# A change to a kernel

A Trainium2 kernel in raw Bass for eight cores. Each change is traced through the code before it is run; then its result is given, and at the end why.

## The inputs

From the reference program:

~~~python
D_MODEL = 1024
BATCH = 1
SEQ = 512
DEPTH = 1
CONV_GROUPS = 8
ATTN_HEADS = 8
HEAD_DIM = D_MODEL // (CONV_GROUPS + ATTN_HEADS)
CONV_WIDTH = CONV_GROUPS * HEAD_DIM
ATTN_WIDTH = ATTN_HEADS * HEAD_DIM
MIX_WIDTH = CONV_WIDTH + ATTN_WIDTH
IN_WIDTH = 3 * CONV_WIDTH + 3 * ATTN_WIDTH
CONV_K = 3
MOBA_BLOCK = 256
MOBA_TOPK = 3
ATTN_Q_CHUNK = 64
PEER_HEADS = 8
PEER_NKEYS = 128
PEER_N_EXPERTS = PEER_NKEYS * PEER_NKEYS
PEER_DKEY = 256
PEER_TOPK = 16
PEER_TOKEN_CHUNK = 128
NORM_EPS = 1e-6
NEG_INF = -1e30
kernel_name = "hybrid_conv_moba_peer_block"
_drawn_inputs = setup_inputs
def setup_inputs(seed: int = 0) -> dict:
    key = jax.random.key(seed)
    ks = jax.random.split(key, 16)
    D = D_MODEL
    def nrm(k, shape, scale):
        return jax.random.normal(k, shape, jnp.float32) * scale
    return {
        "x": nrm(ks[0], (BATCH, SEQ, D), 1.0),
        "c": nrm(ks[1], (BATCH, D), 1.0),
        "ada_w": nrm(ks[2], (DEPTH, D, 6 * D), 0.5 * D ** -0.5),
        "ada_b": nrm(ks[3], (DEPTH, 6 * D), 0.02),
        "mix_pre_gain": 1.0 + nrm(ks[4], (DEPTH, D), 0.02),
        "mix_post_gain": 1.0 + nrm(ks[5], (DEPTH, D), 0.02),
        "w_in": nrm(ks[6], (DEPTH, D, IN_WIDTH), D ** -0.5),
        "conv_w": nrm(ks[7], (DEPTH, CONV_K, CONV_WIDTH), CONV_K ** -0.5),
        "group_gain": 1.0 + nrm(ks[8], (DEPTH, MIX_WIDTH), 0.02),
        "w_out": nrm(ks[9], (DEPTH, MIX_WIDTH, D), MIX_WIDTH ** -0.5),
        "ffn_pre_gain": 1.0 + nrm(ks[10], (DEPTH, D), 0.02),
        "ffn_post_gain": 1.0 + nrm(ks[11], (DEPTH, D), 0.02),
        "peer_wq": nrm(ks[12], (DEPTH, D, PEER_HEADS * PEER_DKEY), D ** -0.5),
        "peer_keys": nrm(ks[13], (DEPTH, PEER_HEADS, 2, PEER_NKEYS, PEER_DKEY // 2), (PEER_DKEY // 2) ** -0.5),
        "peer_u": nrm(ks[14], (DEPTH, PEER_N_EXPERTS, D), D ** -0.5),
        "peer_v": nrm(ks[15], (DEPTH, PEER_N_EXPERTS, D), D ** -0.5),
    }
def setup_inputs(seed=0):
    import zlib
    import numpy as np
    out = dict(_drawn_inputs(seed))
    spreads = {}
    factors = {}
    for name, (base, spread) in spreads.items():
        noise = np.random.default_rng([zlib.crc32(name.encode()), seed]).standard_normal(out[name].shape)
        drawn = base * np.exp(spread * noise) if base else spread * noise
        out[name] = __import__('jax').numpy.asarray(drawn.astype(out[name].dtype))
    for name, factor in factors.items():
        out[name] = (out[name] * factor).astype(out[name].dtype)
    return out
~~~

## The kernel

This version passes the check below. Parts that the changes do not touch are left out, as marked.

~~~python
from contextlib import ExitStack
import numpy as np
import concourse.bass as bass
from concourse import mybir
from concourse.alu_op_type import AluOpType as ALU
ACT = mybir.ActivationFunctionType
F32 = mybir.dt.float32
F16 = mybir.dt.float16
BF16 = mybir.dt.bfloat16
U32 = mybir.dt.uint32
AX = mybir.AxisListType
CORES = 8
P = 128
D = 1024
T = 512
OWN = T // CORES
HALO = 2
KC = D // P
TT = T // P
BANK = 512
HD = 64
HEADS = 8
PAIRS = HEADS // 2
CONV = 512
HALF = D // 2
GROUPS = D // HD
PH = 8
PG = PH // 2
NK = 128
K16 = 16
EPS = 1e-6
NEG = -1e30
LOG_EXP_TABLES = 6
W_SCALE = 256.0
PG1, PG1P, PGG, PG2, PG2P, PB, PC, PL, NPAR = 0, 8, 16, 24, 32, 40, 88, 96, 97
SH1, SC1, GT1, SH2, SC2, GT2 = (8 * j for j in range(6))
SLOT = 2048
STREAM = ([("ada", SC1), ("ada", SH1), ("k", 0), ("v", 0), ("ada", SC1 + 2), ("ada", SH1 + 2),
# ... lines 39 to 41 left out
          + [("ada", SH2 + 2 * j) for j in range(4)] + [("wout", j) for j in (0, 2, 1, 3)]
          + [("wq", j) for j in (0, 4, 1, 5, 2, 6, 3, 7)] + [("ada", GT2 + 2 * j) for j in range(4)])
WIN_COL = {"gb": 0, "gc": 512, "hx": 1024, "q": 1536, "k": 2048, "v": 2560}
SLOT_AT = {s: n for n, s in enumerate(STREAM)}
RING = 12
ADA_SEEN = list(np.cumsum([2 * (kind == "ada") for kind, _ in STREAM]))
W_SEEN = list(np.cumsum([kind != "ada" for kind, _ in STREAM]))
RELEASED = [0, 1, 4, 5, 6, 7, 2, 3, 10, 11, 16, 17, 18, 19, 8, 21, 9, 22, 23, 12, 13, 24, 14, 15, 20, 28, 25, 29, 30,
            26, 27, 31] + list(range(32, len(STREAM)))
SLOT_OF, TURN_OF = list(range(RING)), [1] * RING
for n in range(RING, len(STREAM)):
    SLOT_OF.append(SLOT_OF[RELEASED[n - RING]])
    TURN_OF.append(TURN_OF[RELEASED[n - RING]] + 1)
LAST_USE = RELEASED[len(STREAM) - RING:]
BLOCKS = PG * K16
BATCH = 2
BATCHES = BLOCKS // BATCH
W_BUFS = 8 // BATCH
SPLIT = BLOCKS - BATCH
PQ_COLS = (slice(0, 2 * P), slice(2 * P, 4 * P), slice(4 * P, 8 * P))
PQ_HEADS = ((0,), (1,), (2, 3))
class Chain:
    def __init__(self, eng, sem):
        self.eng, self.sem, self.n = eng, sem, 0
    def mark(self, ins):
        self.n += 1
        ins.then_inc(self.sem, 1)
        return self.n
    def settle(self, n=None):
        self.eng.wait_ge(self.sem, self.n if n is None else n)
    def link(self, ins):
        self.mark(ins)
        self.settle()
def build(nc, xT, par, conv_row, mask_row, keys, stream, uv, out):
    with ExitStack() as ctx:
        def sb(name, shape, dt=F32):
            return ctx.enter_context(nc.sbuf_tensor(name, shape, dt))
        def sem(name):
            return ctx.enter_context(nc.semaphore(name))
        psum = ctx.enter_context(nc.psum_tensor("psum", [P, 8 * BANK], F32))
        def bank(b, n=1):
            return psum[:, BANK * b:BANK * (b + n)]
        ring = sb("ring", [P, RING, SLOT])
        hT = sb("hT", [P, KC, T])
# ... lines 86 to 89 left out
        rows = sb("rows", [P, 4, HALF])
        x_sb = sb("x_sb", [P, HALF])
        h2 = sb("h2", [P, HALF])
        tmp = sb("tmp", [P, HALF])
        silu_col = sb("silu_col", [P, KC])
        silu_c = sb("silu_c", [P, D])
        keys_sb = sb("keys_sb", [P, 2 * PH, NK])
        par_sb = sb("par_sb", [P, NPAR])
        mod = sb("mod", [P, 48])
# ... lines 99 to 103 left out
        ident = sb("ident", [P, P])
# ... lines 105 to 119 left out
        norm = sb("norm", [P, 3])
# ... lines 121 to 161 left out
        s_ada = sem("mod_column_ready")
        s_mod = sem("mod_ready")
# ... lines 164 to 199 left out
        s_row = sem("row_spread")
        s_rowev = sem("row_ready")
        s_half = sem("half_sums_ready")
        s_whole = sem("token_sums_ready")
        s_nrstd = sem("token_rstd_ready")
# ... lines 205 to 214 left out
        s_idx = sem("row_indices_ready")
        s_gate = sem("gate_exp_ready")
        s_gath = [sem(f"block_in{j}") for j in range(RING)]
        s_vrow = [sem(f"last_v_in{j}") for j in range(BATCH)]
        s_hidx = sem("half_row_indices_ready")
        s_dot = sem("dot_ready")
        s_gelu = sem("gelu_ready")
        s_wd = sem("weights_ready")
        s_vacc = sem("v_row_added")
        s_fin = sem("out_ready")
        s_out = sem("out_stored")
        s_dve = sem("dve_chain")
        s_act = sem("act_chain")
        s_pool = sem("pool_chain")
        def landed(eng, kind, j):
            n = SLOT_AT[(kind, j)]
            eng.wait_ge(s_slot[SLOT_OF[n]], 16 * TURN_OF[n])
            return ring[:, SLOT_OF[n], :]
        def low_part(w):
            return w[:, 0:SLOT // 2].bitcast(F16)
        def block(n):
            return ring[:, SLOT_OF[LAST_USE[n % RING]], :]
        def u_rows(eng, n):
            eng.wait_ge(s_gath[n % RING], 16 * (n // RING + 1))
            return block(n)[:, 0:D]
        def v_rows(eng, n):
            if n >= SPLIT:
                eng.wait_ge(s_vrow[n - SPLIT], 16)
            else:
                eng.wait_ge(s_gath[n % RING], 16 * (n // RING + 1))
            return block(n)[:, D:2 * D]
        KEY_BANK, VALUE_BANK, ATT_BANK, PROB_BANK = (4, 5, 6, 7), (0, 1, 2, 3), (0, 1, 2, 3), (0, 1, 2, 3)
        SILU_BANK, TAP_BANK, OWN_BANK = 1, (3, 4, 5), 6
        STAT_BANK, GBQ_BANK, QT_BANK, GC_BANK, HX_BANK, CONV_BANK, PV_BANK = 0, 4, 5, 6, 7, 4, 5
        YT_BANK, MIX_BANK, SUM_BANK, ROW_BANK, H2T_BANK, TWIN_BANK = (6, 7), 4, 5, (0, 1, 2, 3), 6, 0
        PQ_BANK, PQT_BANK, SCORE_BANK, V_BANK, LAST_SUM_BANK = (4, 7, 3), (2, 6, 2), (5, 4, 7, 2), 6, 5
        program = ctx.enter_context(nc.Block())
        @program.sync
        def _(sp):
            for j in range(KC // 2):
                sp.dma_start(hT[:, 2 * j:2 * j + 2, :], xT[:, 2 * j:2 * j + 2, :]).then_inc(s_x[j], 16)
            for n, (kind, j) in enumerate(STREAM):
                if n >= RING:
                    last = RELEASED[n - RING]
                    if STREAM[last][0] == "ada":
                        sp.wait_ge(s_ada, int(ADA_SEEN[last]))
                    else:
                        sp.wait_ge(s_wused, int(W_SEEN[last]))
                sp.dma_start(ring[:, SLOT_OF[n], :], stream[n]).then_inc(s_slot[SLOT_OF[n]], 16)
                if (kind, j) == ("ada", GT1 + 6):
                    sp.dma_start(keys_sb[:, :, :], keys).then_inc(s_keys, 16)
            sp.wait_ge(s_fin, 1)
            sp.dma_start(out[:, 0:HALF // 2], tmp[:, 0:HALF // 2]).then_inc(s_out, 16)
            sp.wait_ge(s_out, 32)
        @program.gpsimd
        def _(pool):
            ch = Chain(pool, s_pool)
            ch.link(pool.memset(ones[:, :], 1.0))
            ch.link(pool.memset(eps_sb[:, :], EPS))
            ch.link(pool.memset(q_blk[:, :, :], 0.0))
            ch.link(pool.memset(ident[:, :], 0.0))
            ch.link(pool.affine_select(out=ident[:, :], in_=ident[:, :], compare_op=ALU.not_equal, fill=1.0,
                                       base=0, pattern=[[-1, P]], channel_multiplier=1))
            for a in range(2):
                ch.link(pool.tensor_tensor(out=twins[:, OWN * a:OWN * a + OWN], in0=ident[:, 0:OWN],
                                           in1=ident[:, OWN:P], op=ALU.add))
            ch.link(pool.tensor_copy(twins_bf[:, :], twins[:, :]))
            pool.iota(iota16[:, :], pattern=[[1, K16]], base=0, channel_multiplier=0,
                      allow_small_or_imprecise_dtypes=True).then_inc(s_const, 1)
            ch.link(pool.memset(ones_bf[:, :], 1.0))
            ch.link(pool.memset(later[:, :], 0.0))
            ch.link(pool.affine_select(out=later[:, :], in_=later[:, :], compare_op=ALU.is_ge, fill=NEG,
                                       base=0, pattern=[[-1, OWN]], channel_multiplier=1))
            pool.tensor_copy(later_bf[:, :], later[:, :]).then_inc(s_later, 1)
            for n in range(BLOCKS):
                g, k = n // K16, n % K16
                if k % 8 == 0:
                    pool.wait_ge(s_idx, 2 * g + k // 8 + 1)
                if n < RING:
                    last = LAST_USE[n]
                    if STREAM[last][0] == "ada":
                        pool.wait_ge(s_ada, int(ADA_SEEN[last]))
                    else:
                        pool.wait_ge(s_wused, int(W_SEEN[last]))
                else:
                    pool.wait_ge(s_vacc, n - RING + 1)
                if n < SPLIT:
                    pool.indirect_dma_start(out=block(n), out_offset=None, in_=uv,
                                            in_offset=bass.IndirectOffsetOnAxis(ap=row_idx[:, g, k:k + 1], axis=0)
                                            ).then_inc(s_gath[n % RING], 16)
                else:
                    if n == SPLIT:
                        pool.wait_ge(s_hidx, 1)
                    pool.indirect_dma_start(
                        out=block(n)[:, 0:D], out_offset=None, in_=uv_half,
                        in_offset=bass.IndirectOffsetOnAxis(ap=half_idx[:, 0, n - SPLIT:n - SPLIT + 1], axis=0)
                    ).then_inc(s_gath[n % RING], 16)
            for j in range(BATCH):
                pool.indirect_dma_start(
                    out=block(SPLIT + j)[:, D:2 * D], out_offset=None, in_=uv_half,
                    in_offset=bass.IndirectOffsetOnAxis(ap=half_idx[:, 1, j:j + 1], axis=0)
                ).then_inc(s_vrow[j], 16)
        @program.scalar
        def _(act):
            ch = Chain(act, s_act)
            tmp_sq = h2[:, :]
            def log_exp_tables():
                act.add_instruction(mybir.InstLoadActFuncSet(
                    name=nc.get_next_instruction_name(), engine=mybir.EngineType.Activation, ins=[], outs=[],
                    act_func_set_id=LOG_EXP_TABLES))
            def inverse_root(dst, src, width, part=slice(0, P)):
                ch.link(act.activation(dst, src, ACT.Ln, bias=eps_sb[part, :], scale=1.0 / width))
                return act.activation(dst, dst, ACT.Exp, scale=-0.5)
            act.dma_start(par_sb[:, :], par).then_inc(s_par, 16)
            act.dma_start(taps_row.rearrange("p t n -> p (t n)"), conv_row).then_inc(s_conv_in, 16)
            act.dma_start(mask_sb[:, :], mask_row).then_inc(s_mask, 16)
            act.wait_ge(s_par, 16)
            act.activation(silu_col[:, :], par_sb[:, PC:PC + KC], ACT.Silu).then_inc(s_silu, 1)
            log_exp_tables()
            for kc in range(KC):
# ... lines 335 to 349 left out
            def modulate(kc):
                act.wait_ge(s_hmod, kc // 2 + 1)
                act.wait_ge(s_h32, kc + 1)
                scaled, shift = sq[:, kc % 2, :], mod[:, SH1 + kc:SH1 + kc + 1]
                act.activation(h_hi[:, kc, :], scaled, ACT.Identity, bias=shift).then_inc(s_hhi, 1)
                act.activation(h_own[:, kc, :], scaled[:, 0:OWN + HALO], ACT.Identity, bias=shift).then_inc(s_hown, 1)
            def weight_high(kind, half):
                act.activation(w_hi[kind][:, half, :], landed(act, kind, half), ACT.Copy, scale=W_SCALE
                               ).then_inc(s_whi, 1)
# ... lines 359 to 368 left out
            act.wait_ge(s_mask, 16)
            act.activation(mask_bf[:, :], mask_sb[:, :], ACT.Copy).then_inc(s_maskbf, 1)
            act.wait_ge(s_wused, 3)
            for j in range(TT):
                act.activation(kT[:, j, :], bank(KEY_BANK[j]), ACT.Copy, scale=1.0 / W_SCALE).then_inc(s_kT, 1)
            act.wait_ge(s_wused, 4)
            for j in range(TT):
                act.activation(v_tok[:, j, :], bank(VALUE_BANK[j]), ACT.Copy, scale=1.0 / W_SCALE).then_inc(s_v, 1)
            act.wait_ge(s_wused, 8)
            act.activation(gbq_sb[OWN:P, :], bank(GBQ_BANK)[OWN:P, :], ACT.Copy, scale=HD ** -0.5).then_inc(s_gbq, 1)
            act.activation(gbq_sb[0:OWN, :], bank(GBQ_BANK)[0:OWN, :], ACT.Copy).then_inc(s_gbq, 1)
            act.wait_ge(s_qtr, 1)
            q_t = bank(QT_BANK).rearrange("p (h t) -> p h t", t=P)
            act.activation(q_blk[0:HD, :, 0:OWN], q_t[0:HD, :, OWN:P], ACT.Copy).then_inc(s_qblk, 1)
            act.activation(q_blk[HD:P, :, OWN:P], q_t[HD:P, :, OWN:P], ACT.Copy).then_inc(s_qblk, 1)
            for hp in range(PAIRS):
                act.wait_ge(s_nmax, hp + 1)
                act.activation(probs[:, hp, :], bank(ATT_BANK[hp]), ACT.Exp, bias=negmax[:, hp:hp + 1],
                               accum_out=psums[:, hp:hp + 1]).then_inc(s_exp, 1)
            act.wait_ge(s_wused, 10)
            act.activation(gc_sb[0:OWN + HALO, :], bank(GC_BANK)[0:OWN + HALO, :], ACT.Copy).then_inc(s_gc, 1)
            for hp in range(PAIRS):
                act.wait_ge(s_ptr, hp + 1)
                act.activation(probsT[:, hp, :], bank(PROB_BANK[hp]), ACT.Copy).then_inc(s_pT, 1)
            act.wait_ge(s_gss, 1)
            inverse_root(gsum[0:OWN, :], gsum[0:OWN, :], HD, slice(0, OWN)).then_inc(s_grstd, 1)
            act.wait_ge(s_pv, 1)
            act.activation(y_sq[OWN:P, :], bank(PV_BANK)[OWN:P, :], ACT.Square).then_inc(s_ya, 1)
            act.wait_ge(s_gss, 2)
            inverse_root(gsum[OWN:P, :], gsum[OWN:P, :], HD, slice(OWN, P)).then_inc(s_grstd, 1)
            def modulation_row(r):
                act.wait_ge(s_row, r + 1)
                act.activation(rows[:, r, :], bank(ROW_BANK[r]), ACT.Copy).then_inc(s_rowev, 1)
            def token_norm(r, src, sum_bank):
                act.activation(tmp_sq, src, ACT.Square, accum_out=norm[:, r:r + 1]).then_inc(s_half, 1)
                act.wait_ge(s_whole, r + 1)
                inverse_root(norm[:, r:r + 1], bank(sum_bank)[:, 0:1], D).then_inc(s_nrstd, 1)
            modulation_row(0)
            modulation_row(1)
# ... lines 408 to 414 left out
            for j, cols in enumerate(PQ_COLS):
# ... lines 416 to 418 left out
                else:
                    act.wait_ge(s_wused, 16 + 4 * j)
                act.activation(pq[:, cols], bank(PQ_BANK[j])[:, 0:n], ACT.Copy).then_inc(s_pq, 1)
                act.wait_ge(s_pqtr, j + 1)
                act.activation(pqT[:, cols], bank(PQT_BANK[j])[:, 0:n], ACT.Copy).then_inc(s_pqT, 1)
            def gate_exp(g):
                act.wait_ge(s_idx, 2 * g + 2)
                act.activation(gate[:, g, :], best_v[:, g, :], ACT.Exp, bias=neg_best[:, g:g + 1],
                               accum_out=gate_sum[:, g:g + 1]).then_inc(s_gate, 1)
            gate_exp(0)
            modulation_row(3)
            gate_exp(1)
            for b in range(BATCHES):
                g, k = b * BATCH // K16, b * BATCH % K16
                if k == 0 and 1 <= g < PG - 1:
                    gate_exp(g + 1)
                act.wait_ge(s_dot, (b + 1) * BATCH)
                act.activation(gelu[:, g, k:k + BATCH], dots[:, g, k:k + BATCH], ACT.Gelu_apprx_tanh
                               ).then_inc(s_gelu, 1)
            log_exp_tables()
            act.wait_ge(s_vacc, BLOCKS)
            token_norm(2, bank(V_BANK), LAST_SUM_BANK)
            act.wait_ge(s_fin, 2)
            act.dma_start(out[:, HALF // 2:HALF], tmp[:, HALF // 2:HALF]).then_inc(s_out, 16)
        @program.vector
        def _(dve):
            ch = Chain(dve, s_dve)
            def ada_slot(first, silu=silu_c[:, :]):
                w = landed(dve, "ada", first)
                for j in range(2):
                    col = first + j
                    dve.tensor_tensor_reduce(out=w[:, D * j:D * j + D], in0=w[:, D * j:D * j + D],
                                             in1=silu, scale=1.0, scalar=0.0, op0=ALU.mult, op1=ALU.add,
                                             accum_out=mod[:, col:col + 1]).then_inc(s_ada, 1)
            def add_bias(col, n=8):
                dve.wait_ge(s_ada, int(ADA_SEEN[SLOT_AT[("ada", col + n - 2)]]))
                return dve.tensor_tensor(mod[:, col:col + n], mod[:, col:col + n], par_sb[:, PB + col:PB + col + n],
                                         ALU.add)
            def scale_of(col, gain, n=8):
                return dve.scalar_tensor_tensor(out=mod[:, col:col + n], in0=mod[:, col:col + n], scalar=1.0,
                                                in1=par_sb[:, gain:gain + n], op0=ALU.add, op1=ALU.mult)
            def gate_of(col, gain):
                return dve.tensor_tensor(mod[:, col:col + 8], mod[:, col:col + 8], par_sb[:, gain:gain + 8], ALU.mult)
            sq_sum = h2[:, :]
            for kc in range(1, KC):
                dve.wait_ge(s_sq, kc + 1)
                if kc > 1:
                    dve.wait_ge(s_sqsum, kc - 1)
                dve.tensor_tensor(sq_sum, sq[:, 0, :] if kc == 1 else sq_sum, sq[:, kc % 2, :], ALU.add
                                  ).then_inc(s_sqsum, 1)
            def scale_h(kc):
                if kc >= 2:
                    dve.wait_ge(s_hown, kc - 1)
                    dve.wait_ge(s_hlo, kc - 1)
                dve.scalar_tensor_tensor(out=sq[:, kc % 2, :], in0=hT[:, kc, :], scalar=mod[:, SC1 + kc:SC1 + kc + 1],
                                         in1=rstd[:, :], op0=ALU.mult, op1=ALU.mult).then_inc(s_h32, 1)
            def low_of_h(kc):
                dve.wait_ge(s_hhi, kc + 1)
                dve.scalar_tensor_tensor(out=h_lo[:, kc, :], in0=sq[:, kc % 2, :],
                                         scalar=mod[:, SH1 + kc:SH1 + kc + 1], in1=h_hi[:, kc, :],
                                         op0=ALU.add, op1=ALU.subtract).then_inc(s_hlo, 1)
            def weight_low(kind, half, done):
                w = landed(dve, kind, half)
                dve.wait_ge(s_whi, 2 * half + (1 if kind == "k" else 2))
                dve.scalar_tensor_tensor(out=low_part(w), in0=w, scalar=W_SCALE, in1=w_hi[kind][:, half, :],
                                         op0=ALU.mult, op1=ALU.subtract).then_inc(done, 1)
            dve.wait_ge(s_par, 16)
            dve.wait_ge(s_spread, 1)
            for j in range(4):
# ... lines 488 to 493 left out
                ada_slot(SH1 + 2 * j, silu)
                add_bias(SH1 + 2 * j, 2).then_inc(s_hmod, 1)
                if j == 0:
                    dve.wait_ge(s_rstd, 1)
# ... lines 498 to 500 left out
                if j == 0:
                    dve.tensor_copy(silu_c[:, :], bank(SILU_BANK, 2)).then_inc(s_siluc, 1)
                low_of_h(2 * j)
                if j == 0:
# ... lines 505 to 514 left out
            ch.link(add_bias(GT1))
            gate_of(GT1, PG1P).then_inc(s_mod, 1)
            for j in range(4):
                ada_slot(SC2 + 2 * j)
            ch.link(add_bias(SC2))
            scale_of(SC2, PG2).then_inc(s_mod, 1)
            for hp in range(PAIRS):
                dve.wait_ge(s_score, hp + 1)
# ... lines 523 to 541 left out
            ada_slot(SH2 + 6)
            add_bias(SH2).then_inc(s_mod, 1)
            def transposed(a):
                dve.wait_ge(s_ytr, a + 1)
                half = slice(KC // 2 * a, KC // 2 * a + KC // 2)
                dve.tensor_tensor(yT[:, half, :], bank(YT_BANK[a])[:, 0:PAIRS * OWN].rearrange("p (k t) -> p k t", t=OWN),
                                  par_sb[:, PGG:PGG + KC][:, half].unsqueeze(2).to_broadcast([P, KC // 2, OWN]),
                                  ALU.mult).then_inc(s_yT, 1)
            dve.wait_ge(s_conv, 1)
            dve.wait_ge(s_gbq, 2)
            ch.link(dve.tensor_tensor(y[0:OWN, :], bank(CONV_BANK)[0:OWN, :], gbq_sb[0:OWN, :], ALU.mult))
            def group_sums(part):
                dve.tensor_reduce(gsum[part, :], y_sq[part, :].rearrange("p (g d) -> p g d", d=HD), AX.X, ALU.add
                                  ).then_inc(s_gss, 1)
            def group_scaled(part, src):
                dve.tensor_tensor(y[part, :].rearrange("p (g d) -> p g d", d=HD),
                                  src.rearrange("p (g d) -> p g d", d=HD),
                                  gsum[part, :].unsqueeze(2).to_broadcast([OWN, GROUPS // 2, HD]), ALU.mult
                                  ).then_inc(s_y, 1)
# ... lines 561 to 570 left out
            transposed(1)
            dve.wait_ge(s_rowev, 1)
            dve.wait_ge(s_own, 2)
            dve.wait_ge(s_half, 1)
            ch.link(dve.tensor_tensor(tmp[:, :], bank(MIX_BANK), rows[:, 0, :], ALU.mult))
            dve.wait_ge(s_nrstd, 1)
            dve.scalar_tensor_tensor(out=x_sb[:, :], in0=tmp[:, :], scalar=norm[:, 0:1], in1=x_sb[:, :],
                                     op0=ALU.mult, op1=ALU.add).then_inc(s_x1, 1)
            dve.wait_ge(s_rowev, 2)
            dve.wait_ge(s_x1, 1)
            ch.link(dve.tensor_tensor(tmp[:, :], x_sb[:, :], rows[:, 1, :], ALU.mult))
            dve.wait_ge(s_nrstd, 2)
            dve.wait_ge(s_row, 3)
            dve.scalar_tensor_tensor(out=h2[:, :], in0=tmp[:, :], scalar=norm[:, 1:2], in1=bank(ROW_BANK[2]),
                                     op0=ALU.mult, op1=ALU.add).then_inc(s_h2, 1)
            def top8(units, r):
                part = slice(8 * r, 8 * r + 8)
                def step(put, seen=None):
                    marks = []
                    for n, (vals, idx, src, left) in enumerate(units):
                        if seen is not None:
                            ch.settle(seen[n])
                        marks.append(ch.mark(put(vals, idx, left if r else src, src, left)))
                    return marks
# ... lines 595 to 601 left out
            def key_round(g, r):
                src = bank(SCORE_BANK[g])[:, 0:2 * NK]
                top8([(top_v[:, p, :], top_i[:, p, :], src[:, NK * p:NK * p + NK], work[:, p, :])
                      for p in range(2)], r)
            def add_first_scores():
                dve.tensor_copy(top_f[:, :, 0:8], top_i[:, :, 0:8])
                ch.link(dve.tensor_tensor(cand8.rearrange("p (a b) -> p a b", a=8),
                                          top_v[:, 0, 0:8].unsqueeze(2).to_broadcast([P, 8, 8]),
                                          top_v[:, 1, 0:8].unsqueeze(1).to_broadcast([P, 8, 8]), ALU.add))
            def add_scores():
                dve.tensor_copy(top_f[:, :, 8:K16], top_i[:, :, 8:K16])
                ch.link(dve.tensor_tensor(cand.rearrange("p (a b) -> p a b", a=K16),
                                          top_v[:, 0, :].unsqueeze(2).to_broadcast([P, K16, K16]),
                                          top_v[:, 1, :].unsqueeze(1).to_broadcast([P, K16, K16]), ALU.add))
            def expert_round(g, r):
                part, width, here, bits = (slice(0, 8), 8, cand8, 3) if r == 0 else (slice(8, K16), K16, cand, 4)
                top8([(best_v[:, g, :], best_p[:, :], here, cand2)], r)
                if r == 0:
                    dve.tensor_scalar(neg_best[:, g:g + 1], best_v[:, g, 0:1], -1.0, None, ALU.mult)
                dve.tensor_scalar(rank[:, 0, part], best_p[:, part], bits, None, ALU.logical_shift_right)
                ch.link(dve.tensor_scalar(rank[:, 1, part], best_p[:, part], width - 1, None, ALU.bitwise_and))
                hits = hot[:, 0:16 * width].rearrange("p (h k a) -> p h k a", h=2, a=width)
                ch.link(dve.tensor_tensor(hits, rank[:, :, part].unsqueeze(3).to_broadcast([P, 2, 8, width]),
                                          iota16[:, 0:width].unsqueeze(1).unsqueeze(1).to_broadcast([P, 2, 8, width]),
                                          ALU.is_equal))
                ch.link(dve.tensor_tensor(hits, hits, top_f[:, :, 0:width].unsqueeze(2).to_broadcast([P, 2, 8, width]),
                                          ALU.mult))
                ch.link(dve.tensor_reduce(sel[:, :, part], hits, AX.X, ALU.add))
                dve.scalar_tensor_tensor(out=row_idx[:, g, part], in0=sel[:, 0, part], scalar=float(NK),
                                         in1=sel[:, 1, part], op0=ALU.mult, op1=ALU.add).then_inc(s_idx, 1)
            def split_last_rows():
                dve.wait_ge(s_idx, 2 * PG)
                ch.link(dve.tensor_copy(half_f[:, :], row_idx[:, PG - 1, K16 - BATCH:K16]))
                dve.tensor_scalar(half_idx[:, 0, :], half_f[:, :], 2.0, None, ALU.mult)
                dve.tensor_scalar(half_idx[:, 1, :], half_f[:, :], 2.0, 1.0, ALU.mult, ALU.add).then_inc(s_hidx, 1)
            def gates(g):
                dve.wait_ge(s_gate, g + 1)
                ch.link(dve.reciprocal(gate_sum[:, g:g + 1], gate_sum[:, g:g + 1]))
                ch.link(dve.tensor_scalar(gate[:, g, :], gate[:, g, :], gate_sum[:, g:g + 1], None, ALU.mult))
            def dot_batch(b):
                dve.wait_ge(s_twin, 2)
                for n in range(BATCH * b, BATCH * b + BATCH):
                    w = u_rows(dve, n)
                    dve.tensor_tensor_reduce(out=w, in0=w, in1=bank(TWIN_BANK, 2), scale=1.0, scalar=0.0, op0=ALU.mult,
                                             op1=ALU.add, accum_out=dots[:, n // K16, n % K16:n % K16 + 1]
                                             ).then_inc(s_dot, 1)
            def weigh_batch(b):
                g, k = b * BATCH // K16, b * BATCH % K16
                part = slice(k, k + BATCH)
                dve.wait_ge(s_gelu, b + 1)
                ch.link(dve.tensor_tensor(w_row[:, g, part], gelu[:, g, part], gate[:, g, part], ALU.mult))
                if b >= W_BUFS:
                    dve.wait_ge(s_vacc, (b - W_BUFS + 1) * BATCH)
                dve.tensor_tensor(w_diag[:, b % W_BUFS, :, :], twins[:, 0:OWN].unsqueeze(1).to_broadcast([P, BATCH, OWN]),
                                  w_row[:, g, part].unsqueeze(2).to_broadcast([P, BATCH, OWN]), ALU.mult
                                  ).then_inc(s_wd, 1)
            def choose(g):
                dve.wait_ge(s_ps, g + 1)
                key_round(g, 0)
                add_first_scores()
                expert_round(g, 0)
                key_round(g, 1)
                add_scores()
                expert_round(g, 1)
            choose(0)
            for j in range(4):
                ada_slot(GT2 + 2 * j)
            ch.link(add_bias(GT2))
            gate_of(GT2, PG2P).then_inc(s_mod, 1)
            choose(1)
            for b in range(BATCHES):
                g, step = b * BATCH // K16, b % (K16 // BATCH)
                if step == 0:
                    gates(g)
                dot_batch(b)
                weigh_batch(b)
                later_g = g + 2
                if later_g < PG:
# ... lines 680 to 683 left out
                    elif step == 2:
                        expert_round(later_g, 0)
                    elif step == 4:
                        key_round(later_g, 1)
                        add_scores()
                    elif step == 6:
                        expert_round(later_g, 1)
                        if later_g == PG - 1:
                            split_last_rows()
            dve.wait_ge(s_rowev, 3)
            dve.wait_ge(s_half, 3)
            ch.link(dve.tensor_tensor(tmp[:, :], bank(V_BANK), rows[:, 3, :], ALU.mult))
            dve.wait_ge(s_nrstd, 3)
            for a in range(2):
                part = slice(HALF // 2 * a, HALF // 2 * a + HALF // 2)
                dve.scalar_tensor_tensor(out=tmp[:, part], in0=tmp[:, part], scalar=norm[:, 2:3], in1=x_sb[:, part],
                                         op0=ALU.mult, op1=ALU.add).then_inc(s_fin, 1)
        @program.tensor
        def _(pe):
            def project(kind, dst, lhs, kcs=range(KC)):
                for kc in kcs:
                    half, k = kc // 4, kc % 4
                    w = landed(pe, kind, half)
                    ins = pe.matmul(dst, lhs(kc), w[:, BANK * k:BANK * k + BANK], start=(kc == 0), stop=(kc == KC - 1))
                    if k == 3:
                        ins.then_inc(s_wused, 1)
            def project_half(first, second, half, dst, lhs, ks=range(4)):
                w = [landed(pe, kind, j) for kind, j in (first, second)]
                for k in ks:
                    kc = 4 * half + k
                    for a in range(2):
                        ins = pe.matmul(dst[OWN * a:OWN * a + OWN, :], lhs(kc), w[a][:, BANK * k:BANK * k + BANK],
                                        start=(kc == 0), stop=(kc == KC - 1))
                        if k == 3:
                            ins.then_inc(s_wused, 1)
            def spread_row(r, col):
                for j in range(KC // 2):
                    for a in range(2):
                        c = col + KC // 2 * a + j
                        ins = pe.matmul(bank(ROW_BANK[r])[OWN * a:OWN * a + OWN, P * j:P * j + P],
                                        mod[:, c:c + 1].to_broadcast([P, OWN]), ident[:, :], start=True, stop=True)
                ins.then_inc(s_row, 1)
            def keep_busy(times, spare=7):
                for _ in range(times):
                    pe.matmul(bank(spare)[:, 0:P], ident[:, :], ident[:, :], start=True, stop=True)
            def add_halves(r, sum_bank):
                pe.wait_ge(s_half, r + 1)
                pe.matmul(bank(sum_bank)[:, 0:1], twins[:, :], norm[:, r:r + 1], start=True, stop=True
                          ).then_inc(s_whole, 1)
# ... lines 733 to 743 left out
            pe.wait_ge(s_sqsum, KC - 1)
            pe.matmul(bank(STAT_BANK), ones[:, :], h2[:, :], start=True, stop=True).then_inc(s_stat, 1)
            for kc in range(KC):
                pe.wait_ge(s_x[kc // 2], 16)
# ... lines 748 to 761 left out
                def keys_part(w, h, start=False, stop=False):
                    for j in range(TT):
                        ins = pe.matmul(bank(KEY_BANK[j]), w[:, BANK * k + P * j:BANK * k + P * j + P], h[:, kc, :],
                                        start=start, stop=stop)
                    return ins
                def values_part(h, w, start=False, stop=False):
                    for j in range(TT):
                        ins = pe.matmul(bank(VALUE_BANK[j]), h[:, kc, P * j:P * j + P],
                                        w[:, BANK * k:BANK * k + BANK], start=start, stop=stop)
                    return ins
# ... lines 772 to 790 left out
            def gc(kcs):
                project("gc", bank(GC_BANK)[0:OWN + HALO, :], lambda kc: h_own[:, kc, :], kcs)
# ... lines 793 to 802 left out
            for hp in range(PAIRS):
                pe.matmul(bank(ATT_BANK[hp]), q_blk[:, hp, :], kT[:, hp, :], start=True, stop=False)
                pe.matmul(bank(ATT_BANK[hp]), ones_bf[:, :], mask_bf[:, :], start=False, stop=False)
                pe.matmul(bank(ATT_BANK[hp])[:, HALO:HALO + OWN], twins_bf[0:OWN, :], later_bf[:, :], start=False,
                          stop=True).then_inc(s_score, 1)
            gc(range(3, KC))
            project("hx", bank(HX_BANK)[0:OWN + HALO, :], lambda kc: h_own[:, kc, :])
# ... lines 810 to 820 left out
            def transpose_heads(a):
                part = slice(OWN * a, OWN * a + OWN)
                for j in range(KC // 2):
                    ins = pe.transpose(bank(YT_BANK[a])[:, OWN * j:OWN * j + OWN], y[part, P * j:P * j + P],
                                       ident[part, part])
                ins.then_inc(s_ytr, 1)
            def mix(half):
                pe.wait_ge(s_yT, half + 1)
                project_half(("wout", half), ("wout", 2 + half), half, bank(MIX_BANK), lambda kc: yT[:, kc, :])
# ... lines 830 to 836 left out
            ins.then_inc(s_pv, 1)
            pe.wait_ge(s_mod, 2)
            spread_row(0, GT1)
            pe.wait_ge(s_y, 1)
# ... lines 841 to 846 left out
            add_halves(0, SUM_BANK)
            pe.wait_ge(s_mod, 3)
            spread_row(2, SH2)
            add_halves(1, SUM_BANK)
# ... lines 851 to 854 left out
            def twin_rows(a):
                part = slice(OWN * a, OWN * a + OWN)
                pe.matmul(bank(TWIN_BANK + a), twins[part, :], h2[part, :], start=True, stop=True).then_inc(s_twin, 1)
            def expert_queries(part):
                cols = PQ_COLS[part]
# ... lines 860 to 870 left out
            def transpose_queries(part):
                cols = PQ_COLS[part]
                pe.wait_ge(s_pq, part + 1)
                for at in range(cols.start, cols.stop, P):
                    ins = pe.transpose(bank(PQT_BANK[part])[:, at - cols.start:at - cols.start + P], pq[:, at:at + P],
                                       ident[:, :])
                ins.then_inc(s_pqtr, 1)
            def expert_scores(part):
                pe.wait_ge(s_pqT, part + 1)
                for g in PQ_HEADS[part]:
                    for p in range(2):
                        for hh in range(2):
                            at = P * (2 * g + p) + OWN * hh
                            ins = pe.matmul(bank(SCORE_BANK[g])[OWN * hh:OWN * hh + OWN, NK * p:NK * p + NK],
                                            pqT[:, at:at + OWN], keys_sb[:, 2 * (PG * hh + g) + p, :],
                                            start=True, stop=True)
                    ins.then_inc(s_ps, 1)
            pe.wait_ge(s_h2T, 1)
            pe.wait_ge(s_rowev, 2)
            pe.wait_ge(s_keys, 16)
            expert_queries(0)
            transpose_queries(0)
            expert_scores(0)
            twin_rows(0)
            twin_rows(1)
            expert_queries(1)
            transpose_queries(1)
            expert_scores(1)
            expert_queries(2)
            transpose_queries(2)
            expert_scores(2)
            pe.wait_ge(s_mod, 4)
            spread_row(3, GT2)
            for n in range(BLOCKS):
                if n % BATCH == 0:
                    pe.wait_ge(s_wd, n // BATCH + 1)
                w = v_rows(pe, n)
                for a in range(2):
                    ins = pe.matmul(bank(V_BANK)[OWN * a:OWN * a + OWN, :], w_diag[:, n // BATCH % W_BUFS, n % BATCH, :],
                                    w[:, BANK * a:BANK * a + BANK], start=(n == 0), stop=(n == BLOCKS - 1))
                ins.then_inc(s_vacc, 1)
                if n % BATCH == BATCH - 1 and BLOCKS - 12 <= n < BLOCKS - 1:
                    keep_busy(7)
            add_halves(2, LAST_SUM_BANK)
def slots(w, cols):
    w = w[:, cols:cols + 512].reshape(2, 4, P, 512)
    return w.transpose(0, 2, 1, 3).reshape(2, P, SLOT)
def columns(vec):
    return vec.reshape(-1, P).T
def kernel(**inputs):
    import concourse.bacc as bacc
    from concourse.bass_utils import run_bass_kernel_spmd as run
    i = {k: np.asarray(a) for k, a in inputs.items()}
    ada = i["ada_w"][0].T.reshape(48, P, D)
    stream = np.empty((len(STREAM), P, SLOT), np.float32)
    for n, (kind, j) in enumerate(STREAM):
        if kind == "ada":
            stream[n] = ada[j:j + 2].transpose(1, 0, 2).reshape(P, SLOT)
        else:
            w, col = ((i["w_out"][0], 512 * (j // 2)) if kind == "wout" else
                      (i["peer_wq"][0], 512 * (j // 2)) if kind == "wq" else (i["w_in"][0], WIN_COL[kind]))
            stream[n] = slots(w, col)[j % 2]
    x = i["x"][0]
    par = np.concatenate([columns(i[n][0]) for n in (
        "mix_pre_gain", "mix_post_gain", "group_gain", "ffn_pre_gain", "ffn_post_gain", "ada_b")]
        + [columns(i["c"])], axis=1)
    shared = {
        "conv_row": np.ascontiguousarray(i["conv_w"][0].reshape(1, 3 * CONV)),
        "keys": np.ascontiguousarray(i["peer_keys"][0].reshape(2 * PH, NK, P).transpose(2, 0, 1)),
        "stream": stream,
        "uv": np.concatenate([i["peer_u"][0], i["peer_v"][0]], axis=1),
    }
    maps = []
    for core in range(CORES):
        order = (OWN * core - HALO + np.arange(T)) % T
        own = OWN * core + np.arange(OWN)
        mask_row = np.where(order > own[-1], NEG, 0.0).astype(np.float32).reshape(1, T)
        there = np.ones((P, 1), np.float32)
        there[0:HALO, 0] = order[0:HALO] < OWN * core
        maps.append({
            "xT": np.ascontiguousarray(x[order].T.reshape(KC, P, T).transpose(1, 0, 2)),
            "par": np.concatenate([par, there], axis=1),
            "conv_row": shared["conv_row"],
            "mask_row": mask_row,
            **{n: shared[n] for n in ("keys", "stream", "uv")},
        })
    nc = bacc.Bacc("TRN2", target_bir_lowering=False, num_devices=1)
    args = [nc.dram_tensor(name, a.shape, mybir.dt.from_np(a.dtype), kind="ExternalInput").ap()
            for name, a in maps[0].items()]
    out = nc.dram_tensor("out", (P, HALF), F32, kind="ExternalOutput").ap()
    build(nc, *args, out)
    r = run(nc, maps, core_ids=list(range(CORES)))
    halves = np.stack([r.results[core]["out"] for core in range(CORES)]).reshape(CORES, 2, OWN, HALF)
    return np.ascontiguousarray(halves.transpose(0, 2, 1, 3)).reshape(1, T, D)
~~~

## The check

Each version is built for the chip and then run in the instruction-level simulator with its race detector on. The run must end, and the outputs must be finite and agree with the reference within bounds. A version can fail by a data race, a semaphore race, a deadlock, NaN or inf, wrong values, a read of memory that it has not written, or a refusal by the build. The simulator fills memory that was never written with NaN and refuses most reads of bytes that still belong to an earlier tile.

## Change 1, to the kernel above

~~~diff
--- before.py
+++ after.py
@@ -23,6 +23,7 @@
 PAIRS = HEADS // 2
 CONV = 512
 HALF = D // 2
+MID = HALF // 2
 GROUPS = D // HD
 PH = 8
 PG = PH // 2
@@ -48,11 +49,12 @@
 W_SEEN = list(np.cumsum([kind != "ada" for kind, _ in STREAM]))
 RELEASED = [0, 1, 4, 5, 6, 7, 2, 3, 10, 11, 16, 17, 18, 19, 8, 21, 9, 22, 23, 12, 13, 24, 14, 15, 20, 28, 25, 29, 30,
             26, 27, 31] + list(range(32, len(STREAM)))
+STREAMED = len(STREAM) - 1
 SLOT_OF, TURN_OF = list(range(RING)), [1] * RING
-for n in range(RING, len(STREAM)):
+for n in range(RING, STREAMED):
     SLOT_OF.append(SLOT_OF[RELEASED[n - RING]])
     TURN_OF.append(TURN_OF[RELEASED[n - RING]] + 1)
-LAST_USE = RELEASED[len(STREAM) - RING:]
+LAST_USE = RELEASED[STREAMED - RING:STREAMED]
 BLOCKS = PG * K16
 BATCH = 2
 BATCHES = BLOCKS // BATCH
@@ -72,7 +74,7 @@
     def link(self, ins):
         self.mark(ins)
         self.settle()
-def build(nc, xT, par, conv_row, mask_row, keys, stream, uv, out):
+def build(nc, xT, par, conv_row, mask_row, keys, stream, last_gate, uv, out):
     with ExitStack() as ctx:
         def sb(name, shape, dt=F32):
             return ctx.enter_context(nc.sbuf_tensor(name, shape, dt))
@@ -221,7 +223,11 @@
         s_gelu = sem("gelu_ready")
         s_wd = sem("weights_ready")
         s_vacc = sem("v_row_added")
-        s_fin = sem("out_ready")
+        s_gate_in = [sem(f"last_gate_in{j}") for j in range(2)]
+        s_lrow = sem("last_gate_spread")
+        s_scaled = sem("last_sums_scaled")
+        s_vgate = sem("gated_sums_ready")
+        s_first, s_low, s_fin = (sem(f"out_ready_{n}") for n in ("first", "low", "last"))
         s_out = sem("out_stored")
         s_dve = sem("dve_chain")
         s_act = sem("act_chain")
@@ -253,7 +259,7 @@
         def _(sp):
             for j in range(KC // 2):
                 sp.dma_start(hT[:, 2 * j:2 * j + 2, :], xT[:, 2 * j:2 * j + 2, :]).then_inc(s_x[j], 16)
-            for n, (kind, j) in enumerate(STREAM):
+            for n, (kind, j) in enumerate(STREAM[:STREAMED]):
                 if n >= RING:
                     last = RELEASED[n - RING]
                     if STREAM[last][0] == "ada":
@@ -263,9 +269,11 @@
                 sp.dma_start(ring[:, SLOT_OF[n], :], stream[n]).then_inc(s_slot[SLOT_OF[n]], 16)
                 if (kind, j) == ("ada", GT1 + 6):
                     sp.dma_start(keys_sb[:, :, :], keys).then_inc(s_keys, 16)
+            sp.wait_ge(s_first, 1)
+            sp.dma_start(out[:, 0:MID], tmp[:, 0:MID]).then_inc(s_out, 16)
             sp.wait_ge(s_fin, 1)
-            sp.dma_start(out[:, 0:HALF // 2], tmp[:, 0:HALF // 2]).then_inc(s_out, 16)
-            sp.wait_ge(s_out, 32)
+            sp.dma_start(out[OWN:P, MID:HALF], tmp[OWN:P, MID:HALF]).then_inc(s_out, 16)
+            sp.wait_ge(s_out, 48)
         @program.gpsimd
         def _(pool):
             ch = Chain(pool, s_pool)
@@ -314,6 +322,15 @@
                     out=block(SPLIT + j)[:, D:2 * D], out_offset=None, in_=uv_half,
                     in_offset=bass.IndirectOffsetOnAxis(ap=half_idx[:, 1, j:j + 1], axis=0)
                 ).then_inc(s_vrow[j], 16)
+            pool.wait_ge(s_vacc, BLOCKS - RING + 1)
+            for j in range(2):
+                pool.dma_start(block(BLOCKS)[:, D * j:D * j + D], last_gate[j]).then_inc(s_gate_in[j], 16)
+            low, right = slice(0, OWN), slice(MID, HALF)
+            pool.wait_ge(s_vgate, 1)
+            pool.wait_ge(s_nrstd, 3)
+            ch.link(pool.tensor_scalar(tmp[low, right], tmp[low, right], norm[low, 2:3], None, ALU.mult))
+            pool.tensor_tensor(out=tmp[low, right], in0=tmp[low, right], in1=x_sb[low, right], op=ALU.add
+                               ).then_inc(s_low, 1)
         @program.scalar
         def _(act):
             ch = Chain(act, s_act)
@@ -426,7 +443,9 @@
                 act.activation(gate[:, g, :], best_v[:, g, :], ACT.Exp, bias=neg_best[:, g:g + 1],
                                accum_out=gate_sum[:, g:g + 1]).then_inc(s_gate, 1)
             gate_exp(0)
-            modulation_row(3)
+            act.wait_ge(s_row, 4)
+            act.activation(rows[:, 3, 0:MID], bank(ROW_BANK[3])[:, 0:MID], ACT.Copy).then_inc(s_rowev, 1)
+            act.activation(rows[0:OWN, 3, MID:HALF], bank(ROW_BANK[3])[0:OWN, MID:HALF], ACT.Copy).then_inc(s_rowev, 1)
             gate_exp(1)
             for b in range(BATCHES):
                 g, k = b * BATCH // K16, b * BATCH % K16
@@ -438,8 +457,12 @@
             log_exp_tables()
             act.wait_ge(s_vacc, BLOCKS)
             token_norm(2, bank(V_BANK), LAST_SUM_BANK)
-            act.wait_ge(s_fin, 2)
-            act.dma_start(out[:, HALF // 2:HALF], tmp[:, HALF // 2:HALF]).then_inc(s_out, 16)
+            act.wait_ge(s_nrstd, 3)
+            act.wait_ge(s_vgate, 2)
+            act.activation(tmp_sq[OWN:P, MID:HALF], bank(V_BANK)[OWN:P, MID:HALF], ACT.Copy, scale=norm[OWN:P, 2:3]
+                           ).then_inc(s_scaled, 1)
+            act.wait_ge(s_low, 1)
+            act.dma_start(out[0:OWN, MID:HALF], tmp[0:OWN, MID:HALF]).then_inc(s_out, 16)
         @program.vector
         def _(dve):
             ch = Chain(dve, s_dve)
@@ -457,8 +480,8 @@
             def scale_of(col, gain, n=8):
                 return dve.scalar_tensor_tensor(out=mod[:, col:col + n], in0=mod[:, col:col + n], scalar=1.0,
                                                 in1=par_sb[:, gain:gain + n], op0=ALU.add, op1=ALU.mult)
-            def gate_of(col, gain):
-                return dve.tensor_tensor(mod[:, col:col + 8], mod[:, col:col + 8], par_sb[:, gain:gain + 8], ALU.mult)
+            def gate_of(col, gain, n=8):
+                return dve.tensor_tensor(mod[:, col:col + n], mod[:, col:col + n], par_sb[:, gain:gain + n], ALU.mult)
             sq_sum = h2[:, :]
             for kc in range(1, KC):
                 dve.wait_ge(s_sq, kc + 1)
@@ -664,10 +687,10 @@
                 add_scores()
                 expert_round(g, 1)
             choose(0)
-            for j in range(4):
+            for j in range(3):
                 ada_slot(GT2 + 2 * j)
-            ch.link(add_bias(GT2))
-            gate_of(GT2, PG2P).then_inc(s_mod, 1)
+            ch.link(add_bias(GT2, 6))
+            gate_of(GT2, PG2P, 6).then_inc(s_mod, 1)
             choose(1)
             for b in range(BATCHES):
                 g, step = b * BATCH // K16, b % (K16 // BATCH)
@@ -690,14 +713,32 @@
                         expert_round(later_g, 1)
                         if later_g == PG - 1:
                             split_last_rows()
-            dve.wait_ge(s_rowev, 3)
+            def last_gate_column(j):
+                w, col = block(BLOCKS)[:, D * j:D * j + D], GT2 + 6 + j
+                dve.wait_ge(s_gate_in[j], 16)
+                dve.tensor_tensor_reduce(out=w, in0=w, in1=silu_c[:, :], scale=1.0, scalar=0.0, op0=ALU.mult,
+                                         op1=ALU.add, accum_out=mod[:, col:col + 1]).then_inc(s_ada, 1)
+                dve.wait_ge(s_ada, int(ADA_SEEN[-1]) - 1 + j)
+                dve.scalar_tensor_tensor(out=mod[:, col:col + 1], in0=mod[:, col:col + 1],
+                                         scalar=par_sb[:, PB + col:PB + col + 1],
+                                         in1=par_sb[:, PG2P + 6 + j:PG2P + 7 + j], op0=ALU.add, op1=ALU.mult
+                                         ).then_inc(s_mod, 1)
+            low, high, left, right = slice(0, OWN), slice(OWN, P), slice(0, MID), slice(MID, HALF)
+            last_gate_column(0)
+            dve.wait_ge(s_rowev, 4)
             dve.wait_ge(s_half, 3)
-            ch.link(dve.tensor_tensor(tmp[:, :], bank(V_BANK), rows[:, 3, :], ALU.mult))
+            dve.tensor_tensor(tmp[low, right], bank(V_BANK)[low, right], rows[low, 3, right], ALU.mult
+                              ).then_inc(s_vgate, 1)
+            dve.tensor_tensor(tmp[:, left], bank(V_BANK)[:, left], rows[:, 3, left], ALU.mult).then_inc(s_vgate, 1)
+            last_gate_column(1)
             dve.wait_ge(s_nrstd, 3)
-            for a in range(2):
-                part = slice(HALF // 2 * a, HALF // 2 * a + HALF // 2)
-                dve.scalar_tensor_tensor(out=tmp[:, part], in0=tmp[:, part], scalar=norm[:, 2:3], in1=x_sb[:, part],
-                                         op0=ALU.mult, op1=ALU.add).then_inc(s_fin, 1)
+            dve.wait_ge(s_vgate, 2)
+            dve.scalar_tensor_tensor(out=tmp[:, left], in0=tmp[:, left], scalar=norm[:, 2:3], in1=x_sb[:, left],
+                                     op0=ALU.mult, op1=ALU.add).then_inc(s_first, 1)
+            dve.wait_ge(s_scaled, 1)
+            dve.wait_ge(s_lrow, 2)
+            ch.link(dve.tensor_tensor(tmp[high, right], bank(ROW_BANK[3])[high, right], h2[high, right], ALU.mult))
+            dve.tensor_tensor(tmp[high, right], tmp[high, right], x_sb[high, right], ALU.add).then_inc(s_fin, 1)
         @program.tensor
         def _(pe):
             def project(kind, dst, lhs, kcs=range(KC)):
@@ -716,9 +757,11 @@
                                         start=(kc == 0), stop=(kc == KC - 1))
                         if k == 3:
                             ins.then_inc(s_wused, 1)
-            def spread_row(r, col):
+            def spread_row(r, col, n=KC):
                 for j in range(KC // 2):
                     for a in range(2):
+                        if KC // 2 * a + j >= n:
+                            continue
                         c = col + KC // 2 * a + j
                         ins = pe.matmul(bank(ROW_BANK[r])[OWN * a:OWN * a + OWN, P * j:P * j + P],
                                         mod[:, c:c + 1].to_broadcast([P, OWN]), ident[:, :], start=True, stop=True)
@@ -900,7 +943,7 @@
             transpose_queries(2)
             expert_scores(2)
             pe.wait_ge(s_mod, 4)
-            spread_row(3, GT2)
+            spread_row(3, GT2, 6)
             for n in range(BLOCKS):
                 if n % BATCH == 0:
                     pe.wait_ge(s_wd, n // BATCH + 1)
@@ -912,6 +955,11 @@
                 if n % BATCH == BATCH - 1 and BLOCKS - 12 <= n < BLOCKS - 1:
                     keep_busy(7)
             add_halves(2, LAST_SUM_BANK)
+            for j in range(2):
+                pe.wait_ge(s_mod, 5 + j)
+                at, c = MID + P * j, GT2 + 6 + j
+                pe.matmul(bank(ROW_BANK[3])[OWN:P, at:at + P], mod[:, c:c + 1].to_broadcast([P, OWN]), ident[:, :],
+                          start=True, stop=True).then_inc(s_lrow, 1)
 def slots(w, cols):
     w = w[:, cols:cols + 512].reshape(2, 4, P, 512)
     return w.transpose(0, 2, 1, 3).reshape(2, P, SLOT)
@@ -937,7 +985,8 @@
     shared = {
         "conv_row": np.ascontiguousarray(i["conv_w"][0].reshape(1, 3 * CONV)),
         "keys": np.ascontiguousarray(i["peer_keys"][0].reshape(2 * PH, NK, P).transpose(2, 0, 1)),
-        "stream": stream,
+        "stream": np.ascontiguousarray(stream[:STREAMED]),
+        "last_gate": np.ascontiguousarray(ada[GT2 + 6:GT2 + 8]),
         "uv": np.concatenate([i["peer_u"][0], i["peer_v"][0]], axis=1),
     }
     maps = []
@@ -952,7 +1001,7 @@
             "par": np.concatenate([par, there], axis=1),
             "conv_row": shared["conv_row"],
             "mask_row": mask_row,
-            **{n: shared[n] for n in ("keys", "stream", "uv")},
+            **{n: shared[n] for n in ("keys", "stream", "last_gate", "uv")},
         })
     nc = bacc.Bacc("TRN2", target_bir_lowering=False, num_devices=1)
     args = [nc.dram_tensor(name, a.shape, mybir.dt.from_np(a.dtype), kind="ExternalInput").ap()
~~~

### Trace

1. The hunks, in order.
- `MID = 256` is new.
- `STREAMED = len(STREAM) - 1` shortens the slot loop and shifts `LAST_USE` by one.
- `build` takes `last_gate`. New semaphores: `s_gate_in` (2), `s_lrow`, `s_scaled`, `s_vgate`, `s_first`, `s_low`; `s_fin` is renamed.
- SP streams 47 slots, then stores `out` left and upper right; `s_out` goes to 48.
- Pool loads two halves into `block(BLOCKS)`, then finishes `tmp[0:64, 256:512]`.
- ACT copies row 3 in two parts (`s_rowev`), scales bank 6 into `h2[64:128, 256:512]`, stores the lower right.
- DVE: `gate_of` takes n; GT2 runs in 6 columns; `last_gate_column` and a new tail touch `mod` 46 and 47, `tmp`, banks 6 and 3.
- PE: `spread_row` takes n; two late matmuls into bank 3 rows 64:128.
- Host: `stream` loses its last slot and `last_gate` is added.

2. Slot bookkeeping. Is the stream 48 long? There are 24 `ada` pairs, 12 from `w_in`, 4 `wout` and 8 `wq`: 48, with `wout` at 32..35, `wq` at 36..43 and GT2 at 44..47. `RELEASED` lists 32 entries and is then the identity. For n = 12..46 the loop consumes `RELEASED[0..34]`, so the unreused holders are `RELEASED[35:47]` = 35..46, twelve distinct slots. `LAST_USE` is exactly that.

3. First use of the gather slots. Block 0 now takes the slot of n = 35, `("wout", 3)`, waiting `s_wused >= W_SEEN[35]` = 16. `project_half` increments per matrix at `k == 3`, so mix raises 12 to 16, the sixteenth being `wout` 3. Blocks 9, 10, 11 take 44, 45, 46 and wait `s_ada` 42, 44, 46. DVE reaches 46 from the three remaining `ada_slot(GT2 + 2 * j)` calls before `choose(1)`. No wait still asks for 48 early. `add_bias(GT2, 6)` looks up `("ada", 44)`, stream index 46, value 46: met.

4. Does `block(64)` overwrite live data? 64 % 12 = 4, whose users are blocks 4, 16, 28, 40, 52. Pool waits `s_vacc >= 53`, which PE reaches after the matmuls of n = 52. Their weights came through `s_wd`, after `s_gelu`, after `s_dot`, so DVE's in-place write of the u half is also finished. Blocks 53..63 sit in slots 5..11 and 0..3. Each half has its own semaphore, waited at 16, the full count that the Trainium skill's DMA page calls landed.

5. `last_gate_column(0)`: `w` is half 0 and col = 46. `tensor_tensor_reduce` raises `s_ada` to 47, and the wait is `48 - 1 + 0` = 47; for j = 1 both are 48. The bias column is `PB + 46` = 86 and 87, below `PC` = 88; the gain is `PG2P + 6 + j`. The value is (sum + bias) * gain, as `add_bias` and `gate_of` gave. `s_mod` stood at 4 after GT2 and becomes 5, then 6. The host's `ada[46:48]` holds those columns in [P, D] form, and the order of `maps` (keys, stream, last_gate, uv) matches `build`.

6. Are the row positions right? `spread_row` puts column `col + 4a + j` at rows 64a and columns 128j. With n = 6 the skipped pairs are a = 1, j = 2 and 3: columns 46 and 47, rows 64:128, offsets 256 and 384. The late matmuls use `at = 256 + 128*j` on `OWN:P`: the same places. The last `ins` becomes a = 0, j = 3, still the last issued, so `s_row` still reaches 4; the PE page states that matmuls complete in program order.

7. Who touches bank 3 around the late matmuls? ACT reads `[:, 0:256]` and `[0:64, 256:512]`, thus never the unwritten quarter. The first read shares quadrants 2 and 3 with the late write. PE waits `s_mod` 5, after DVE's last `weigh_batch`, which waited `s_gelu` 32; those ACT instructions follow both row copies in ACT's FIFO. DVE reads bank 3 only after `s_lrow >= 2`. The second matmul's start flag clears bits, not data, so the first 128 columns stay.

8. Bank 6: ACT's Square against DVE's two multiplications? DVE waits `s_half` 3, the Square's own increment. ACT's second read waits `s_vgate` 2, after both DVE reads. PE's late writes go to banks 5 and 3. No two engines meet in bank 6.

9. `h2` as scratch. The Square writes all of it, then ACT rewrites the upper right. Between them stand `s_half`, PE's add, `s_whole`, and `act.wait_ge(s_nrstd, 3)`; the last also covers `norm[OWN:P, 2:3]` read as a scale. DVE reads `h2` after `s_scaled`. ACT's multiply by a per-partition scale is a stated form of its affine step; the Trainium skill does not say that Copy excludes it.

10. `tmp` by quarters. DVE writes lower right (vgate 1), left (vgate 2), and later upper right. Pool waits vgate 1 and `s_nrstd` 3, scales in place, links, adds `x_sb`, raises `s_low`. After vgate 1 the regions of Pool and DVE are disjoint. All Pool operands are SBUF, so the ban on PSUM is kept. DVE's left half waits vgate 2 before reading itself back; the upper right uses `ch.link`. SBUF pairs start at the same partition. Each quarter computes v * gate * rstd + x.

11. `s_rowev` now counts 1, 2, 3, 4, all by ACT; DVE's earlier waits are 1 and 2, PE's is 2, and the tail's is 4. All of row 3 that DVE reads (`rows[low, 3, right]` and `rows[:, 3, left]`) is written by then.

12. Could the tail cycle? PE finishes 64 v rows needing only `s_wd`; ACT squares; PE's `add_halves(2)` precedes its waits on `s_mod` 5. DVE's column 0 needs only the Pool load; column 1 also stands behind DVE's waits on `s_rowev` 4 and `s_half` 3; `s_nrstd` 3 needs PE's add. ACT's scaled copy needs vgate 2, DVE's upper right needs `s_scaled` and `s_lrow`, ACT's store needs `s_low` from Pool. Every edge points backwards.

13. Stores: left after `s_first`, upper right after `s_fin`, lower right after `s_low`; three disjoint regions covering `out`. They share `s_out`, but the only wait is the full total 48. Seven net semaphores are added; no SBUF tensor is.

14. Weighing: no fault was found. The riskiest access is the load into `block(BLOCKS)` while the last gathers are in use, closed by `pool.wait_ge(s_vacc, BLOCKS - RING + 1)`; next is the reread of bank 6, closed by `act.wait_ge(s_vgate, 2)`. The residue is ACT's Copy with a tensor scale at the builder. The forecast is that the version passes.

Verdict before the run: it passes the check (chance of passing: 86 in 100).

### Result

The version passed the check. It also gave the right result on a Trainium2 chip.

## Why change 1 passed

A near version failed with a data race:

~~~text
PsumBankConflict: PSUM bank conflict (core 0): DVE READ(psum) and the earlier Activation READ(psum) both use PSUM bank 6, partitions 0-31, and nothing orders them: the earlier instruction is Activation instruction #120 and engine DVE is only synchronized with Activation instructions through #119.
Prior Instruction I-688 : ACT Activation wait:S[v_row_added]>=64 out=[dt.float32@h2_set:[[512, 128], [1, 512]], dt.float32@norm_set+2:[[3, 128], [1, 1]]] in=[dt.float32@psum_set+3072:[[4096, 128], [1, 512]], 0, 1, 0] func=ActivationFunctionType.Square  update:S[half_sums_ready]++1
[cut]
~~~

From that version to this one:

~~~diff
--- before.py
+++ after.py
@@ -459,4 +459,5 @@
             token_norm(2, bank(V_BANK), LAST_SUM_BANK)
             act.wait_ge(s_nrstd, 3)
+            act.wait_ge(s_vgate, 2)
             act.activation(tmp_sq[OWN:P, MID:HALF], bank(V_BANK)[OWN:P, MID:HALF], ACT.Copy, scale=norm[OWN:P, 2:3]
                            ).then_inc(s_scaled, 1)
@@ -724,10 +725,10 @@
                                          ).then_inc(s_mod, 1)
             low, high, left, right = slice(0, OWN), slice(OWN, P), slice(0, MID), slice(MID, HALF)
-            dve.wait_ge(s_vacc, BLOCKS)
+            last_gate_column(0)
             dve.wait_ge(s_rowev, 4)
+            dve.wait_ge(s_half, 3)
             dve.tensor_tensor(tmp[low, right], bank(V_BANK)[low, right], rows[low, 3, right], ALU.mult
                               ).then_inc(s_vgate, 1)
             dve.tensor_tensor(tmp[:, left], bank(V_BANK)[:, left], rows[:, 3, left], ALU.mult).then_inc(s_vgate, 1)
-            last_gate_column(0)
             last_gate_column(1)
             dve.wait_ge(s_nrstd, 3)
~~~

The tightest place is PSUM bank 6, `V_BANK`, after the last v row. ACT squares the whole bank in `token_norm(2, bank(V_BANK), LAST_SUM_BANK)` and later rereads rows 64:128, columns 256:512, with a scale. DVE reads the same bank twice to fill `tmp`. The PSUM skill page puts ACT and DVE reads of one bank and quadrant at the same time among the collisions.

Two waits separate them. `dve.wait_ge(s_half, 3)` waits for the increment that the Square itself carries, so both DVE reads follow it. `act.wait_ge(s_vgate, 2)` holds ACT's reread until both DVE multiplications have completed.

The near version had neither. Its DVE waited `dve.wait_ge(s_vacc, BLOCKS)`, the count that also releases the Square: the message shows I-688 waiting `S[v_row_added]>=64`. Matmul completion therefore freed both readers and ordered neither against the other. The message says DVE is synchronized with Activation only through #119, while the Square is #120. The DVE instruction is not named; it is likely the first multiplication into `tmp[low, right]`. The reread's conflict in the near version is not shown: the printed part of the message names only the earlier pair.

The trace in hindsight. The forecast was right. Step 8 decided it: it names both waits on bank 6, and the near version's message shows the Square meeting a DVE read where `s_half` is not waited for. Step 14 ranked the gather slot load first and the bank 6 reread second; the nearby failure lies in bank 6, at the Square. Step 12 is false in one clause: the v rows do not need only `s_wd`, because `v_rows` also waits on `s_gath` or `s_vrow`. Pool issues those gathers before the late load, so the step's conclusion stands. On recount, 48 stream entries, `RELEASED[35:47]`, slot 4 with `s_vacc` 53, `s_ada` 47 and 48, `s_mod` 5 and 6, `s_out` 48 and seven net semaphores hold. Step 3's count of 16 and step 2's 12 `w_in` slots lean partly on left-out lines of `STREAM` and the mix code. The pass settles the doubt over Copy with a tensor scale for the build, and the chip run for the result.

To carry over. When a tail is re-split so that ACT and DVE both read one PSUM bank and quadrant, check that in each such pair the later reader is ordered after the earlier one, as here by a wait on the earlier reader's own increment; a shared wait on the matmul that filled the bank orders neither.
